# A change to a kernel

A Trainium2 kernel in raw Bass. Each change is traced through the code before it is run; then its result is given, and at the end why.

## The inputs

From the reference program:

~~~python
D_MODEL = 1024
BATCH = 1
SEQ = 512
DEPTH = 1
DEC_BATCH = 8
DEC_SEQ = 1
PAST_LEN = 2048
PAGE_SIZE = 128
N_HEADS = 16
HEAD_DIM = 64
N_KV_HEADS = 4
GROUP = N_HEADS // N_KV_HEADS
WINDOW = 128
BLOCK = 128
ROPE_THETA = 500000.0
ROPE_DIM = HEAD_DIM // 4
Q_WIDTH = N_HEADS * HEAD_DIM
KV_WIDTH = N_KV_HEADS * HEAD_DIM
POOL_WINDOWS = (2, 4, 8, 16)
POOL_GROUPS = 4
POOL_WIDTH = D_MODEL // 2
POOL_GROUP_DIM = POOL_WIDTH // POOL_GROUPS
POOL_STATE = max(POOL_WINDOWS) - 1
N_MEM = 256
MEM_HEADS = 4
MEM_HEAD_DIM = 64
MEM_WIDTH = MEM_HEADS * MEM_HEAD_DIM
N_BRANCHES = 3
IN_SIZES = (Q_WIDTH, KV_WIDTH, KV_WIDTH, POOL_WIDTH, MEM_WIDTH, N_BRANCHES * D_MODEL)
IN_WIDTH = sum(IN_SIZES)
N_EXPERT_GROUPS = 4
EXPERTS_PER_GROUP = 4
N_EXPERTS = N_EXPERT_GROUPS * EXPERTS_PER_GROUP
TOP_K_INNER = 2
D_EXPERT = 512
ALPHA = (2.0 * DEPTH) ** 0.25
BETA = (8.0 * DEPTH) ** -0.25
LN_EPS = 1e-5
kernel_name = 'hybrid_swa_pool_memxattn_hmoe_step'
~~~

The reference program's inputs, by name, type and shape:

~~~text
x_prompt: float32 [1, 512, 1024]
x_sample: float32 [8, 1, 1024]
cache_win_k: float32 [1, 8, 128, 4, 64]
cache_win_v: float32 [1, 8, 128, 4, 64]
state_pool: float32 [1, 8, 15, 512]
cache_mem_k: float32 [1, 8, 256, 4, 64]
cache_mem_v: float32 [1, 8, 256, 4, 64]
mem_prompt: float32 [1, 256, 1024]
w_in: float32 [1, 1024, 5376]
sinks: float32 [1, 16]
w_pool_mix: float32 [1, 4, 128, 128]
pool_scale: float32 [1, 512]
w_mem_k: float32 [1, 1024, 256]
w_mem_v: float32 [1, 1024, 256]
w_branch_a: float32 [1, 1024, 1024]
w_branch_b: float32 [1, 512, 1024]
w_branch_c: float32 [1, 256, 1024]
w_out: float32 [1, 1024, 1024]
ln1_g: float32 [1, 1024]
ln1_b: float32 [1, 1024]
w_group: float32 [1, 1024, 4]
b_group: float32 [1, 4]
w_router: float32 [1, 1024, 4, 4]
b_router: float32 [1, 4, 4]
w_gate: float32 [1, 16, 1024, 512]
w_up: float32 [1, 16, 1024, 512]
w_down: float32 [1, 16, 512, 1024]
ln2_g: float32 [1, 1024]
ln2_b: float32 [1, 1024]
~~~

## The kernel

This version passes the check below. Parts that the changes do not touch are left out, as marked.

~~~python
from contextlib import ExitStack
import concourse.bass as bass
from concourse import mybir
F32 = mybir.dt.float32
F32R = mybir.dt.float32r
I32 = mybir.dt.int32
ALU = mybir.AluOpType
ACT = mybir.ActivationFunctionType
AX = mybir.AxisListType
P = 128
D = 1024
KD = D // P
SEQ, NS = 512, 8
T = SEQ + NS
TH = T // 2
TT = 5
TR = T // TT
NB = SEQ // P
HD, NH, NKV, GRP = 64, 16, 4, 4
# ... lines 20 to 22 left out
PST = 15
NG, EG = 4, 4
NE = NG * EG
DE = 512
CAP = P
NOVER = 8
ALPHA = 2.0 ** 0.25
EPS = 1e-5
# ... lines 31 to 36 left out
MPW = MT // 2 * P
PW = 2048
C_ID, C_ROT, C_COS, C_SIN, C_MASK = 0, 128, 256, 776, 1296
C_POOL, C_UP, C_ONE, C_I4, C_I16, C_B1, C_TOK, C_BM, C_I8, C_END = (
    1552, 1616, 1720, 1848, 1852, 1868, 1884, 1889, 1897, 1905)
NCH = NE + NOVER
G_LT, G_BK, G_CH, G_ROW, G_END = 0, 256, 272, 272 + NCH + 1, 272 + NCH + 1 + CAP
Q_SINK, Q_SINKR, Q_PSC, Q_BIAS, Q_END = 0, 16, 17, 21, 41
def decoder_step(nc, a, o):
    ctx = ExitStack()
    with ctx:
        def sem(name):
            return ctx.enter_context(nc.semaphore(name))
        def at(name, offset, shape, dt=F32):
            return nc.alloc_sbuf_tensor_at(name, shape, dt, offset=offset)
        RING, X, Z, OAL = 16512, 74880, 109120, 142400
        OB, OC, ML, CON, PRM, VV, TAIL = 159040, 175680, 184000, 200640, 208320, 211200, 222464
        SL = MPW * 4
# ... lines 55 to 62 left out
        mhi = at("mhi", Z, [P, 8, T], F32R)
# ... lines 64 to 68 left out
        mlo = at("mlo", ML, [P, 8, T], F32R)
        con = at("con", CON, [P, C_END])
        prm = at("prm", PRM, [P, Q_END])
        wmix = at("wmix", PRM + 192, [P, 4, P])
        wrt = at("wrt", PRM + 192 + 2048, [P, KD, 20])
# ... lines 74 to 110 left out
        wohi = at("wohi", X, [P, KD, D], F32R)
        wolo = at("wolo", OAL, [P, KD, D], F32R)
        hall = at("hall", RING + 2 * SL, [TR, TT, D])
        xrow = [at(f"xrow{s}", RING + 2 * SL + 20480 + s * 4096, [TR, D]) for s in range(2)]
        ht = at("ht", RING + 2 * SL + 28672, [P, KD, TR])
        lng = at("lng", VV, [P, D])
        lnb = at("lnb", VV + 4096, [P, D])
# ... lines 118 to 146 stand in the diff
        dest = at("dest", K0 + 288, [P, NCH], I32)
        wslot = at("wslot", K0 + 384, [P, NCH])
        spare = at("spare", K0 + 480, [P, NCH])
        prow = at("prow", K0 + 576, [P, 1])
# ... lines 151 to 156 stand in the diff
            [RING + SL, RING, HALL + 20480, VV, HALL, HALL + MR] + [X + s * MR for s in range(6)])]
        assert (ZP + 3 + 2 * KD) % 2 == 1
        ehi = [at(f"ehi{s}", X + (6 + s) * MR, [P, PW], F32R) for s in range(3)]
# ... lines 160 to 173 left out
        ps = ctx.enter_context(nc.psum_tensor("ps", [P, 8, 512], F32))
        h_dram = nc.dram_tensor("h_dram", (T, D), F32, kind="Internal").ap()
        f_dram = nc.dram_tensor("f_dram", (T + P, D), F32, kind="Internal").ap()
        ident = con[:, C_ID:C_ID + P]
        upper = con[0:TR, C_UP:C_UP + TR]
        ones = con[0:TR, C_ONE:C_ONE + P]
        id_in, con_in, x_in, m_in = sem("id_in"), sem("con_in"), sem("x_in"), sem("m_in")
# ... lines 181 to 198 left out
        qs_ok, kt_ps, kt_ok, ks_ps = sem("qs_ok"), sem("kt_ps"), sem("kt_ok"), sem("ks_ps")
        sw_ps, sw_act, sw_dve = sem("sw_ps"), sem("sw_act"), sem("sw_dve")
# ... lines 201 to 206 stand in the diff
        ht_ps, ht_out, lg_ps, lg_out = sem("ht_ps"), sem("ht_out"), sem("lg_ps"), sem("lg_out")
        rc_in, rd, gd_ok, dist_ok, r_exp, both_ok, rank_ps, list_ok, over_ok = (sem(n) for n in (
            "rc_in", "rd", "gd_ok", "dist_ok", "r_exp", "both_ok", "rank_ps", "list_ok", "over_ok"))
        slot_ps, slot_ok, wslot_ok = sem("slot_ps"), sem("slot_ok"), sem("wslot_ok")
        eraw_in = [sem(f"eraw_in{s}") for s in range(ER)]
        ehi_ok, elo_ok, e_used = sem("ehi_ok"), sem("elo_ok"), sem("e_used")
        slc_seen = sem("slc_seen")
        slc_ok, xet_ps, xet_hi, xet_lo = (sem(n) for n in ("slc_ok", "xet_ps", "xet_hi", "xet_lo"))
        xe_in, y_sent = [sem(f"xe_in{q}") for q in range(2)], sem("y_sent")
# ... lines 216 to 240 left out
        def both_dims(src, n):
            return src.rearrange("p (a n) -> p a n", a=1).broadcast_to([TR, TT, n])
# ... lines 243 to 246 left out
        block = ctx.enter_context(nc.Block())
        @block.sync
        def _(sp):
# ... lines 250 to 262 left out
            sp.dma_start(con[:, P:C_END], a["consts"][:, P:C_END]).then_inc(con_in, 16)
# ... lines 264 to 269 stand in the diff
            with sp.Fori(1, ZP // 2) as i:
# ... lines 271 to 330 left out
            def expert_piece(n, s, src, first=False):
                if not first:
                    sp.wait_ge(ehi_ok, n + 1 - ER)
                    sp.wait_ge(elo_ok, n + 1 - ER)
                sp.dma_start(eraw[s][:, :], src).then_inc(eraw_in[s], 16)
            wg = a["w_gate"].rearrange("e (p h k) n -> e h p (k n)", h=2, k=4)
            wu = a["w_up"].rearrange("e (p h k) n -> e h p (k n)", h=2, k=4)
            wd = a["w_down"].rearrange("e (p h k) n -> e h p (k n)", h=2, k=2)
            def of(w, e, h):
                return w[bass.ds(e, 1), h].rearrange("a p n -> (a p) n")
            for n in range(2):
# ... lines 342 to 365 stand in the diff
                expert_piece(14 + n, 2 + n, wd[1, n])
# ... lines 367 to 406 left out
        def _(ac):
# ... lines 408 to 447 left out
            def mixed(g):
                ac.wait_ge(mix_ps, g + 1)
                ac.activation(halves(obhi[:, g, :]), pair(g % 2), ACT.Identity,
                              scale=prm[:, Q_PSC + g:Q_PSC + g + 1]).then_inc(mix_hi, 1)
            def memt(k):
# ... lines 453 to 459 stand in the diff
                for k in range(2):
# ... lines 461 to 573 left out
            def wo_split(j):
                n = N_O + j
                split(n, n % 2, PW, 16 * (n // 2 + 1), True,
                      out=wohi[:, 2 * j:2 * j + 2, :].rearrange("p k n -> p (k n)"))
# ... lines 578 to 593 left out
            merge(KD - 1, False)
# ... lines 595 to 616 stand in the diff
                    ac.wait_ge(e_used, n - 2)
                ac.activation(ehi[s % 3][:, :], eraw[s][:, :], ACT.Copy).then_inc(ehi_ok, 1)
# ... lines 619 to 634 left out
            def expert(i, odd, y=True, more=True):
# ... lines 636 to 646 left out
                if more:
# ... lines 648 to 660 stand in the diff
            esplit(4, 4, 16)
            esplit(5, 5, 16)
# ... lines 663 to 674 left out
                y_copy(NE - 2 + q, q, 6 * NE - 2 + 2 * q, 16 * (NE - 3 + q))
# ... lines 676 to 681 stand in the diff
                        xet(c)
# ... lines 683 to 701 left out
        def _(pe):
# ... lines 703 to 752 left out
            for g in range(4):
                for u in range(4):
# ... lines 755 to 761 stand in the diff
# ... lines 762 to 987 left out
            for g, (kind, b, h) in enumerate(groups):
# ... lines 989 to 1022 left out
# ... lines 1023 to 1068 stand in the diff
            for u in range(TT):
                last = pe.matmul(ps[0:TR, 7, (u + 1) * NE:(TT + 1) * NE].rearrange("p (t n) -> p t n", n=NE),
# ... lines 1071 to 1084 stand in the diff
                pe.wait_ge(xe_in[q], arrived)
# ... lines 1086 to 1148 left out
            expert(NE // 2 - 1, 1, more=False)
            hidt(NE - 1)
            down(NE - 1, 6 * NE - 2, (1, 2))
# ... lines 1152 to 1157 stand in the diff
# ... lines 1158 to 1165 left out
        def _(ve):
# ... lines 1167 to 1178 left out
            for k in range(KD):
# ... lines 1180 to 1182 left out
                ve.tensor_tensor(xlo[:, k * T:k * T + SEQ], ps[:, 4 + k % 4, :], xhi[:, k * T:k * T + SEQ].bitcast(F32),
                                 ALU.subtract).then_inc(xt_lo, 1)
            split(1, 1, PW, True)
            with ve.Fori(0, ZP // 2 - 1) as i:
# ... lines 1187 to 1193 stand in the diff
                ve.scalar_tensor_tensor(halves(oblo[:, k, :]), pair(k % 2), prm[:, Q_PSC + k:Q_PSC + k + 1],
                                        halves(obhi[:, k, :].bitcast(F32)), ALU.mult, ALU.subtract).then_inc(mix_lo, 1)
# ... lines 1196 to 1369 left out
            def wo_split(j):
                n = N_O + j
                split(n, n % 2, PW, True, out=wolo[:, 2 * j:2 * j + 2, :].rearrange("p k n -> p (k n)"),
                      hi=wohi[:, 2 * j:2 * j + 2, :].rearrange("p k n -> p (k n)"))
            def merge(i, more, first=False):
# ... lines 1375 to 1379 left out
                ve.tensor_tensor(halves(mval[:, :]), pair(0), halves(gate[0][:, :]), ALU.mult).then_inc(m_step, 1)
                if not more:
# ... lines 1382 to 1387 stand in the diff
                ve.wait_ge(gate_out, 3 * i + 3)
                ve.tensor_tensor(halves(gate[2][:, :]), pair(2), halves(gate[2][:, :]), ALU.mult).then_inc(m_step, 1)
                ve.wait_ge(m_step, 4 * i + 4)
# ... lines 1391 to 1393 left out
                ve.wait_ge(m_hi, i + 1)
                ve.tensor_tensor(mlo[:, bass.ds(i, 1), :].rearrange("p a c -> p (a c)"), mval[:, :],
# ... lines 1396 to 1406 stand in the diff
                ve.wait_ge(step, k + 2)
                ve.bn_aggr(ls[:, 12:14], ls[:, 0:12]).then_inc(step, 1)
                ve.wait_ge(step, k + 3)
                ve.tensor_scalar(ls[:, 14:15], ls[:, 13:14], EPS, None, ALU.add).then_inc(step, 1)
            def factor(n, ls, step, k):
                if n:
                    ve.wait_ge(step, k + n)
                if n == 0:
                    ve.reciprocal(ls[:, 16:17], ls[:, 15:16]).then_inc(step, 1)
                elif n == 1:
                    ve.tensor_scalar(ls[:, 17:18], ls[:, 16:17], ls[:, 16:17], ls[:, 14:15], ALU.mult, ALU.mult)\
                      .then_inc(step, 1)
                elif n == 2:
                    ve.tensor_scalar(ls[:, 19:20], ls[:, 17:18], -0.5, 1.5, ALU.mult, ALU.add).then_inc(step, 1)
                elif n == 3:
                    ve.tensor_scalar(ls[:, 18:19], ls[:, 19:20], ls[:, 16:17], None, ALU.mult).then_inc(step, 1)
# ... lines 1423 to 1464 stand in the diff
            link(ve.scalar_tensor_tensor(gk[:, :, :], gk[:, :, :], 100.0, i4, ALU.mult, ALU.add))
            link(ve.tensor_reduce(gi[:, :], gk[:, :, :], AX.X, ALU.min))
# ... lines 1467 to 1470 left out
            def best(value, index, onehot):
# ... lines 1472 to 1474 left out
                link(ve.tensor_reduce(index[:, :], cd[:, :, :], AX.X, ALU.min))
                link(ve.tensor_tensor(onehot, i16, over(index, NE), ALU.is_equal))
            best(m1, i1, picks[:, 0])
# ... lines 1478 to 1543 stand in the diff
                                 xethi[:, :, :].rearrange("p (a k) c -> p a (k c)", a=2).bitcast(F32), ALU.subtract)\
# ... lines 1545 to 1578 left out
            esplit(4, 4)
            esplit(5, 5)
# ... lines 1581 to 1586 stand in the diff
            expert(NE // 2 - 1, 0)
            expert(NE // 2 - 1, 1, False)
            hidt(NE - 1)
# ... lines 1590 to 1595 stand in the diff
                        xet(c)
# ... lines 1597 to 1641 left out
        def _(gp):
            gp.memset(xhi[:, KD * T:XPAD].bitcast(F32), 0.0).then_inc(pad_zero, 1)
            gp.memset(xlo[:, KD * T:XPAD].bitcast(F32), 0.0).then_inc(pad_zero, 1)
            gp.memset(kodd[:, :, :], 0.0).then_inc(pads, 1)
# ... lines 1646 to 1652 stand in the diff
            gp.wait_ge(st_out, 1)
            count = [0]
            def link(ins):
                count[0] += 1
                ins.then_inc(pool_step, 1)
                gp.wait_ge(pool_step, count[0])
# ... lines 1659 to 1710 left out
            def gather(c):
                q = c % 2
# ... lines 1713 to 1718 stand in the diff
                gp.sem_inc(slc_seen, 1)
# ... lines 1720 to 1736 left out
# ... lines 1737 to 1742 stand in the diff
                        gp.wait_ge(xe_in[0], 16 * j + 16 * (NE // 2))
# ... lines 1744 to 1766 left out
    half = HD // 8
# ... lines 1768 to 1859 left out
    for name, shape in outs.items():
# ... lines 1861 to 1864 left out
~~~

## The check

Each version is built for the chip and then run in the instruction-level simulator with its race detector on. The run must end, and the outputs must be finite and agree with the reference within bounds. A version can fail by a data race, a semaphore race, a deadlock, NaN or inf, wrong values, a read of memory that it has not written, or a refusal by the build. The simulator fills memory that was never written with NaN and refuses most reads of bytes that still belong to an earlier tile.

## Change 1, to the kernel above

~~~diff
--- before.py
+++ after.py
@@ -118,29 +118,33 @@
         lstat = [at(f"lstat{s}", VV + 8192 + s * 128, [P, 32]) for s in range(2)]
         R0 = ML
         K0 = VV + 8448
+        K1 = TAIL + 5120
+        gb16 = at("gb16", TAIL, [2 * KD, P])
+        wgb = at("wgb", K1, [P, 2, KD, 20])
+        brow = at("brow", K1 + 1280, [P, 20])
+        l1stat = [at(f"l1stat{t}", TAIL + t * 96, [P, 24]) for t in range(TT)]
         def rt(name, k, shape, dt=F32):
             return at(name, R0 + k * 320, shape, dt)
-        lg = at("lg", R0, [TR, TT, 20])
+        lg = at("lg", TAIL + 512, [TR, TT, 20])
         gm, gd, gs = rt("gm", 2, [TR, TT]), rt("gd", 3, [TR, TT, 4]), rt("gs", 4, [TR, TT])
         gi, gk = rt("gi", 5, [TR, TT]), rt("gk", 6, [TR, TT, 4])
         em, cd = rt("em", 7, [TR, TT, NE]), rt("cd", 8, [TR, TT, NE])
-        picks = at("picks", R0 + 9 * 320, [TR, 2, TT, NE])
+        picks = at("picks", K1, [TR, 2, TT, NE])
+        rankc = at("rankc", K1 + 640, [TR, TT, NE])
+        tokm = at("tokm", K1 + 1152, [TR, 2, TT])
         both = rt("both", 11, [TR, TT, NE])
         m1, m2, i1, i2 = (rt(n, 12 + k, [TR, TT]) for k, n in enumerate(("m1", "m2", "i1", "i2")))
         w12 = at("w12", K0, [TR, 2, TT])
-        rankb, past = rt("rankb", 16, [TR, TT, NE]), rt("past", 17, [TR, TT, NE])
         picked = at("picked", R0 + 18 * 320, [TR, 2, TT, NE])
         slotf = rt("slotf", 20, [TR, 2, TT])
-        nfull, place = rt("nfull", 21, [TR, 2, TT]), rt("place", 22, [TR, 2, TT])
-        oc, excl, base2, incl = (rt(n, 23 + k, [TR, NE]) for k, n in enumerate(("oc", "excl", "base2", "incl")))
-        ocl = at("ocl", R0 + 27 * 320, [TR, NE, NE])
-        ovf, ovi = rt("ovf", 31, [TR, 8, NE]), at("ovi", R0 + 33 * 320, [TR, 8])
+        oc, excl, incl = (at(n, K1 + 960 + 64 * i, [TR, NE]) for i, n in enumerate(("oc", "excl", "incl")))
+        tots = at("tots", K1 + 1216, [TR, NE])
+        ltri = at("ltri", TAIL + 4096, [TR, NE, NE])
+        ocl = at("ocl", K0 + 1216, [TR, NE, NE])
+        ovf, ovi = at("ovf", K0 + 1216, [TR, 8, NE]), at("ovi", K1 + 1280, [TR, 8])
         rcon = at("rcon", R0 + 34 * 320, [P, G_END])
-        atleast = at("atleast", R0 + 40 * 320, [TR, 2, TT, NCH + 1])
-        chunk = at("chunk", R0 + 44 * 320, [TR, 2, TT, NCH])
-        chunkr = at("chunkr", R0 + 47 * 320, [TR, 2, TT, NCH], F32R)
-        chunkw = at("chunkw", R0 + 40 * 320, [TR, 2, TT, NCH])
-        tokm = at("tokm", R0 + 50 * 320, [TR, 2, TT])
+        chunkr = at("chunkr", R0 + 47 * 320, [TR, 2, TT, NE], F32R)
+        chunkw = at("chunkw", R0 + 40 * 320, [TR, 2, TT, NE])
         rowhot = at("rowhot", TAIL, [TR, 2, TT, CAP], F32R)
         ove = at("ove", K0 + 128, [P, 16], I32)
         slots = at("slots", K0 + 192, [P, NCH], I32)
@@ -151,6 +155,13 @@
         pdiag = at("pdiag", K0 + 640, [P, P])
         eone = at("eone", K0 + 1152, [P, 1])
         MR = 8192
+        B0 = RING + 2 * SL
+        brank, bchunk, bpick = (at(n, B0 + 5120 + 320 * i, [TR, TT, NE]) for i, n in enumerate(("brank", "bchunk", "bpick")))
+        bpicked = at("bpicked", B0 + 6400, [TR, 2, TT, NE])
+        bplace, bidx = (at(n, B0 + 7040 + 64 * i, [TR, 2, TT]) for i, n in enumerate(("bplace", "bidx")))
+        bhot = at("bhot", B0, [TR, 2, TT, CAP], F32R)
+        bon, bonw = (at(n, B0 + 7168 + 320 * i, [TR, 2, TT, NOVER]) for i, n in enumerate(("bon", "bonw")))
+        bonr = at("bonr", B0 + 7808, [TR, 2, TT, NOVER], F32R)
         HALL = RING + 2 * SL
         ER = 12
         eraw = [at(f"eraw{s}", offset, [P, PW]) for s, offset in enumerate(
@@ -201,6 +212,7 @@
         sm_ps, sm_act, sm_dve = sem("sm_ps"), sem("sm_act"), sem("sm_dve")
         prod_ps, gate_out, m_step, m_val, m_hi, m_lo = (sem(n) for n in (
             "prod_ps", "gate_out", "m_step", "m_val", "m_hi", "m_lo"))
+        fold_ps, fold_ok = sem("fold_ps"), sem("fold_ok")
         ln_in, xrow_in = sem("ln_in"), [sem(f"xrow_in{s}") for s in range(2)]
         h_ps, h_sum, h_stat, h_root, h_fac, h_nrm, h_gain, h_done, h_last, h_sent = (sem(n) for n in (
             "h_ps", "h_sum", "h_stat", "h_root", "h_fac", "h_nrm", "h_gain", "h_done", "h_last", "h_sent"))
@@ -264,6 +276,8 @@
             sp.dma_start(prm[:, :], a["params"]).then_inc(con_in, 16)
             sp.dma_start(wmix[:, :, :], a["w_pool_mix"].rearrange("g c d -> c g d")).then_inc(con_in, 16)
             sp.dma_start(wrt[:, :, :], a["w_route"]).then_inc(con_in, 16)
+            for n, w in enumerate(("ln1_g", "ln1_b")):
+                sp.dma_start(gb16[KD * n:KD * n + KD, :], a[w].rearrange("a (k p) -> (a k) p", p=P)).then_inc(con_in, 16)
             sp.wait_ge(xt_lo, KD + 1)
             sp.wait_ge(xt_hi, KD + 1)
             sp.dma_start(pstate[:, :], a["state_pool"].rearrange("b r c -> (b r) c")).then_inc(st_in, 16)
@@ -342,24 +356,23 @@
                 sp.wait_ge(hi_split, N_O + 3 + n)
                 sp.wait_ge(lo_split, N_O + 3 + n)
                 expert_piece(n, n, wg[0, n], True)
-            sp.wait_ge(h_sum, TT)
+            sp.wait_ge(h_sum, TT + 1)
+            sp.dma_start(rcon[:, :], a["route_consts"]).then_inc(rc_in, 16)
             expert_piece(2, 2, wu[0, 0], True)
-            sp.dma_start(rcon[:, :], a["route_consts"]).then_inc(rc_in, 16)
             for n in range(2):
                 expert_piece(6 + n, 6 + n, wu[1, n], True)
+            expert_piece(8, 8, wd[0, 0], True)
             sp.wait_ge(h_done, TT - 1)
             sp.wait_ge(h_last, 2)
+            sp.wait_ge(h_sent, 16 * TT)
             expert_piece(3, 3, wu[0, 1], True)
-            sp.wait_ge(lg_ps, TT)
-            sp.wait_ge(h_sent, 16 * TT)
+            sp.wait_ge(xe_in[0], 16)
             for n in range(2):
                 expert_piece(4 + n, 4 + n, wg[1, n], True)
-            for n in range(2):
-                expert_piece(8 + n, 8 + n, wd[0, n], True)
+            expert_piece(9, 9, wd[0, 1], True)
             expert_piece(10, 10, wg[2, 0], True)
-            sp.wait_ge(slc_seen, 2)
+            expert_piece(11, 11, wg[2, 1], True)
             sp.dma_start(f_dram[0:T, :], h_dram).then_inc(f_init, 16)
-            expert_piece(11, 11, wg[2, 1], True)
             for n in range(2):
                 expert_piece(12 + n, n, wu[2, n])
             for n in range(2):
@@ -453,7 +466,7 @@
                 ac.wait_ge(xt_ps, KD + 2 + k)
                 ac.activation(mthi[:, 2 * k:2 * k + 2, :], ps[:, 4 + k, :].rearrange("p (k m) -> p k m", k=2),
                               ACT.Copy).then_inc(xt_hi, 1)
-            ac.wait_ge(con_in, 64)
+            ac.wait_ge(con_in, 96)
             for n in range(2):
                 for k in range(2):
                     mixed(2 * n + k)
@@ -595,22 +608,31 @@
             wo_split(2)
             wo_split(3)
             def turned(t):
-                ac.wait_ge(ht_ps, t + 1)
-                if t:
+                if t < TT - 1:
+                    ac.wait_ge(ht_ps, t + 1)
+                    if t:
+                        ac.wait_ge(lg_ps, t)
+                    ac.activation(ht[:, :, :].rearrange("p (a k) c -> p a (k c)", a=2), ps[:, 4:6, 0:4 * TR], ACT.Copy)\
+                      .then_inc(ht_out, 1)
+                else:
                     ac.wait_ge(lg_ps, t)
-                ac.activation(ht[:, :, :].rearrange("p (a k) c -> p a (k c)", a=2), ps[:, 4:6, 0:4 * TR], ACT.Copy)\
-                  .then_inc(ht_out, 1)
+                    for q in range(2):
+                        ac.wait_ge(ht_ps, t + q + 1)
+                        ac.activation(ht[:, 4 * q:4 * q + 4, :].rearrange("p k c -> p (k c)"), ps[:, 4 + q, 0:4 * TR],
+                                      ACT.Copy).then_inc(ht_out, 1)
+            def rooted(t):
+                ac.wait_ge(h_stat, 4 * t + 4)
+                ac.activation(l1stat[t][0:TR, 15:16], l1stat[t][0:TR, 14:15], ACT.Sqrt).then_inc(h_root, 1)
             for t in range(TT):
-                ls = lstat[t % 2][0:TR]
-                ac.wait_ge(h_stat, 4 * t + 4)
-                ac.activation(ls[:, 15:16], ls[:, 14:15], ACT.Sqrt).then_inc(h_root, 1)
+                ls = l1stat[t][0:TR]
+                if t < TT - 1:
+                    rooted(t)
+                turned(t)
+                if t == TT - 1:
+                    rooted(t)
                 ac.wait_ge(h_fac, 5 * t + 5)
                 ac.activation(hall[:, t, :], hall[:, t, :], ACT.Identity, bias=ls[:, 20:21], scale=ls[:, 18:19])\
                   .then_inc(h_nrm, 1)
-                if t == 0:
-                    continue
-                turned(t - 1)
-            turned(TT - 1)
             def esplit(n, s, arrived, first=False):
                 ac.wait_ge(eraw_in[s], arrived)
                 if not first:
@@ -648,13 +670,15 @@
                     xet(e + 1)
                 piece(e, 4)
                 piece(e, 5)
-            ac.wait_ge(h_ps, TT)
-            for n in range(3):
-                esplit(n, n, 16, True)
+            ac.wait_ge(h_ps, TT + 1)
+            esplit(0, 0, 16, True)
+            esplit(1, 1, 16, True)
             ac.wait_ge(gd_ok, 1)
             ac.activation(gd[:, :, :], gd[:, :, :], ACT.Exp).then_inc(r_exp, 1)
             ac.wait_ge(dist_ok, 1)
             ac.activation(m2[:, :], m2[:, :], ACT.Exp).then_inc(r_exp, 1)
+            ac.activation(eone[:, :], con[:, C_ONE:C_ONE + 1], ACT.Sigmoid)
+            esplit(2, 2, 16, True)
             xet(0)
             esplit(3, 3, 16)
             gated(0, 2)
@@ -676,6 +700,7 @@
             ac.wait_ge(over_ok, 1)
             n_over = ac.value_load(ove[0:1, 8:9], min_val=0, max_val=NOVER)
             with ac.If(n_over > 0):
+                ac.wait_ge(wslot_ok, 2)
                 with ac.Fori(0, NOVER) as j:
                     with ac.If(j < n_over):
                         n, c = 6 * j + 6 * NE, j + NE
@@ -755,7 +780,7 @@
                     last = pe.transpose(ps[:, 4 + g, u * P:u * P + P],
                                         mtok[:, u % 2, (2 * g + u // 2) * P:(2 * g + u // 2) * P + P], ident)
                 last.then_inc(xt_ps, 1)
-            pe.wait_ge(con_in, 64)
+            pe.wait_ge(con_in, 96)
             for g in range(4):
                 pe.wait_ge(pooled_in, g + 1)
                 if g < 2:
@@ -1023,46 +1048,94 @@
                 last.then_inc(o_ps, 1)
                 sample(g)
             merge(0, range(2, 6), True)
+            pe.wait_ge(con_in, 96)
+            pe.wait_ge(sw_act, 4)
+            pe.wait_ge(sw_dve, 12)
+            pe.transpose(ps[:, 7, 0:2 * KD], gb16[:, :], ident[0:2 * KD, 0:2 * KD]).then_inc(fold_ps, 1)
             with pe.Fori(1, KD) as i:
                 merge(i)
+            pe.wait_ge(fold_ok, 2)
+            for k in range(KD):
+                last = pe.matmul(ps[:, 7, 64:104].rearrange("p (u n) -> p u n", u=2), con[:, C_ONE:C_ONE + P],
+                                 wgb[:, :, k, :], start=k == 0, stop=k == KD - 1)
+            last.then_inc(fold_ps, 1)
+            def block(t, k):
+                for h in range(2):
+                    out = ps[0:TR, 2 * (t % 2) + h, :]
+                    mt = slice(t * TR, t * TR + TR)
+                    pe.matmul(out, mhi[:, k, mt], wohi[:, k, h * 512:h * 512 + 512], start=k == 0, stop=False)
+                    pe.matmul(out, mlo[:, k, mt], wohi[:, k, h * 512:h * 512 + 512], start=False, stop=False)
+                    last = pe.matmul(out, mhi[:, k, mt], wolo[:, k, h * 512:h * 512 + 512], start=False,
+                                     stop=k == KD - 1)
+                if k == KD - 1:
+                    last.then_inc(h_ps, 1)
             def project(t):
-                if t >= 2:
-                    pe.wait_ge(h_sum, t - 1)
+                pe.wait_ge(h_sum, t - 1)
                 for k in range(KD):
-                    if t == 0:
+                    block(t, k)
+            def first_two():
+                pe.wait_ge(m_hi, KD - 1)
+                pe.wait_ge(m_lo, KD - 1)
+                for k in range(KD):
+                    if k % 2 == 0:
                         pe.wait_ge(lo_split, N_O + k // 2 + 1)
-                    for h in range(2):
-                        out = ps[0:TR, 2 * (t % 2) + h, :]
-                        mt = slice(t * TR, t * TR + TR)
+                    if k == KD - 1:
+                        pe.wait_ge(m_hi, KD)
+                        pe.wait_ge(m_lo, KD)
+                    for t in range(2):
+                        if k == 0:
+                            pe.wait_ge(m_step, 4 * (KD - 1) + 1 + t)
+                        block(t, k)
+            def halves_of_last():
+                t = TT - 1
+                mt = slice(t * TR, t * TR + TR)
+                pe.wait_ge(h_sum, t - 1)
+                for h in range(2):
+                    out = ps[0:TR, 2 * (t % 2) + h, :]
+                    for k in range(KD):
+                        if h == 1 and k == KD - 3:
+                            logits(t - 1)
+                            turn(t, 0)
                         pe.matmul(out, mhi[:, k, mt], wohi[:, k, h * 512:h * 512 + 512], start=k == 0, stop=False)
                         pe.matmul(out, mlo[:, k, mt], wohi[:, k, h * 512:h * 512 + 512], start=False, stop=False)
                         last = pe.matmul(out, mhi[:, k, mt], wolo[:, k, h * 512:h * 512 + 512], start=False,
                                          stop=k == KD - 1)
-                last.then_inc(h_ps, 1)
-            def route(t):
-                if t < TT - 1:
-                    pe.wait_ge(h_done, t + 1)
+                    last.then_inc(h_ps, 1)
+                    if h == 0:
+                        logits(t - 2)
+                        turn(t - 1)
+            def turn(t, half=None):
+                if half is None:
+                    pe.wait_ge(h_sum, t + 1)
                 else:
-                    pe.wait_ge(h_last, 2)
+                    pe.wait_ge(h_sum, t + half + 1)
                 if t:
                     pe.wait_ge(ht_out, t)
-                for k in range(KD):
+                for k in range(KD) if half is None else range(4 * half, 4 * half + 4):
                     last = pe.transpose(ps[:, 4 + k // 4, (k % 4) * TR:(k % 4) * TR + TR],
                                         hall[:, t, k * P:k * P + P], ident[0:TR, 0:TR])
                 last.then_inc(ht_ps, 1)
+            def logits(t):
+                if t == 0:
+                    pe.wait_ge(fold_ok, 4)
                 pe.wait_ge(ht_out, t + 1)
                 for k in range(KD):
-                    last = pe.matmul(ps[0:TR, 6, t * 20:t * 20 + 20], ht[:, k, :], wrt[:, k, :],
+                    if t == TT - 1 and k == 4:
+                        pe.wait_ge(ht_out, TT + 1)
+                    last = pe.matmul(ps[0:TR, 6 if t == TT - 2 else 7, t * 20:t * 20 + 20], ht[:, k, :], wrt[:, k, :],
                                      start=k == 0, stop=k == KD - 1)
                 last.then_inc(lg_ps, 1)
-            pe.wait_ge(m_hi, KD)
-            pe.wait_ge(m_lo, KD)
-            project(0)
-            project(1)
-            for t in range(TT):
-                if t + 2 < TT:
-                    project(t + 2)
-                route(t)
+            first_two()
+            turn(0)
+            project(2)
+            logits(0)
+            turn(1)
+            project(3)
+            logits(1)
+            turn(2)
+            halves_of_last()
+            turn(TT - 1, 1)
+            logits(TT - 1)
             pe.wait_ge(both_ok, 1)
             flat = both[:, :, :].rearrange("p t n -> p (t n)")
             pe.matmul(ps[0:TR, 7, 0:TT * NE], upper, flat, start=True, stop=False, skip_group_check=True)
@@ -1071,14 +1144,15 @@
                                  ones[:, 0:TR], both[:, u:u + 1, :].broadcast_to([TR, TT - u, NE]),
                                  start=False, stop=u == TT - 1, skip_group_check=True)
             last.then_inc(rank_ps, 1)
-            pe.wait_ge(list_ok, 2)
             for n in range(2 * TT):
-                last = pe.matmul(ps[:, 6, P:P + NCH], rowhot[:, n // TT, n % TT, :], chunkr[:, n // TT, n % TT, :],
+                if n % TT == 0:
+                    pe.wait_ge(list_ok, n // TT + 1)
+                last = pe.matmul(ps[:, 6, P:P + NE], rowhot[:, n // TT, n % TT, :], chunkr[:, n // TT, n % TT, :],
                                  start=n == 0, stop=n == 2 * TT - 1)
             last.then_inc(slot_ps, 1)
             pe.wait_ge(list_ok, 3)
             for n in range(2 * TT):
-                last = pe.matmul(ps[:, 7, P:P + NCH], rowhot[:, n // TT, n % TT, :].bitcast(F32),
+                last = pe.matmul(ps[:, 7, P:P + NE], rowhot[:, n // TT, n % TT, :].bitcast(F32),
                                  chunkw[:, n // TT, n % TT, :], start=n == 0, stop=n == 2 * TT - 1)
             last.then_inc(slot_ps, 1)
             def xet(c, q, arrived, first=False):
@@ -1152,6 +1226,16 @@
             pe.wait_ge(over_ok, 1)
             n_over = pe.value_load(ove[0:1, 8:9], min_val=0, max_val=NOVER)
             with pe.If(n_over > 0):
+                pe.matmul(ps[:, 7, 3 * P:4 * P], con[:, C_ONE:C_ONE + P], pdiag[:, :], start=True, stop=True)\
+                  .then_inc(slot_ps, 1)
+                pe.wait_ge(list_ok, 4)
+                for n in range(2 * TT):
+                    pe.matmul(ps[:, 7, P:P + NOVER], bhot[:, n // TT, n % TT, :], bonr[:, n // TT, n % TT, :],
+                              start=n == 0, stop=n == 2 * TT - 1)
+                for n in range(2 * TT):
+                    last = pe.matmul(ps[:, 7, 2 * P:2 * P + NOVER], bhot[:, n // TT, n % TT, :].bitcast(F32),
+                                     bonw[:, n // TT, n % TT, :], start=n == 0, stop=n == 2 * TT - 1)
+                last.then_inc(slot_ps, 1)
                 with pe.Fori(0, NOVER) as j:
                     with pe.If(j < n_over):
                         n, c = 6 * j + 6 * NE, j + NE
@@ -1187,7 +1271,7 @@
                 for j in range(2):
                     split(2 * i + j + 2, j, PW)
             split(N_V, 0, PW)
-            ve.wait_ge(con_in, 64)
+            ve.wait_ge(con_in, 96)
             ve.tensor_scalar(nsink[:, :], prm[:, 0:17], -1.0, None, ALU.mult).then_inc(prep, 1)
             for k in range(4):
                 ve.wait_ge(mix_hi, k + 1)
@@ -1382,6 +1466,8 @@
                     wo_split(0)
                 ve.wait_ge(prod_ps, 5 * i + 5)
                 ve.tensor_tensor(halves(gate[1][:, :]), pair(1), halves(gate[1][:, :]), ALU.mult).then_inc(m_step, 1)
+                if not more:
+                    wo_split(1)
                 ve.wait_ge(m_step, 4 * i + 2)
                 ve.tensor_tensor(mval[:, :], mval[:, :], gate[1][:, :], ALU.add).then_inc(m_step, 1)
                 ve.wait_ge(piece_used, 2 * i + N_G + 2)
@@ -1396,11 +1482,20 @@
                                  mhi[:, bass.ds(i, 1), :].rearrange("p a c -> p (a c)").bitcast(F32),
                                  ALU.subtract).then_inc(m_lo, 1)
             merge(0, True, True)
+            ve.wait_ge(fold_ps, 1)
+            for n in range(2):
+                ve.tensor_tensor(wgb[:, n, :, :], wrt[:, :, :],
+                                 ps[:, 7, KD * n:KD * n + KD].rearrange("p (k a) -> p k a", a=1).broadcast_to([P, KD, 20]),
+                                 ALU.mult).then_inc(fold_ok, 1)
             with ve.Fori(1, KD - 1) as i:
                 merge(i, True)
             merge(KD - 1, False)
-            for j in range(1, 4):
+            for j in range(2, 4):
                 wo_split(j)
+            ve.wait_ge(fold_ps, 2)
+            ve.scalar_tensor_tensor(wrt[:, :, :], ps[:, 7, 64:84].rearrange("p (a n) -> p a n", a=1).broadcast_to([P, KD, 20]),
+                                    -1.0 / D, wgb[:, 0, :, :], ALU.mult, ALU.add).then_inc(fold_ok, 1)
+            ve.tensor_tensor(brow[:, :], ps[:, 7, 84:104], prm[:, Q_BIAS:Q_BIAS + 20], ALU.add).then_inc(fold_ok, 1)
             def spread(x, ls, step, k):
                 for h in range(2):
                     ve.bn_stats(ls[:, 6 * h:6 * h + 6], x[:, 512 * h:512 * h + 512]).then_inc(step, 1)
@@ -1423,42 +1518,67 @@
                 else:
                     ve.tensor_scalar(ls[:, 20:21], ls[:, 12:13], ls[:, 18:19], -1.0, ALU.mult, ALU.mult)\
                       .then_inc(step, 1)
-            for t in range(TT):
-                ve.wait_ge(xrow_in[t % 2], 16 * (t // 2 + 1) + 16 * (t == TT - 1))
+            count = [0]
+            def link(ins):
+                count[0] += 1
+                ins.then_inc(rd, 1)
+                ve.wait_ge(rd, count[0])
+            def logit(t):
+                ve.wait_ge(lg_ps, max(t + 1, TT - 2))
+                if t == TT - 1:
+                    ve.wait_ge(h_fac, 5 * t + 4)
+                count[0] += 1
+                ve.scalar_tensor_tensor(lg[:, t, :], ps[0:TR, 6 if t == TT - 2 else 7, 20 * t:20 * t + 20], l1stat[t][0:TR, 18:19], brow[0:TR, :],
+                                        ALU.mult, ALU.add).then_inc(rd, 1)
+            def summed(t, cols):
+                ve.scalar_tensor_tensor(hall[:, t, cols], xrow[t % 2][:, cols], ALPHA,
+                                        ps[0:TR, 2 * (t % 2):2 * (t % 2) + 2, :].rearrange("p a n -> p (a n)")[:, cols],
+                                        ALU.mult, ALU.add).then_inc(h_sum, 1)
+            def stats(x, ls, h):
+                ve.bn_stats(ls[:, 6 * h:6 * h + 6], x[:, 512 * h:512 * h + 512]).then_inc(h_stat, 1)
+            for t in range(TT - 1):
+                ve.wait_ge(xrow_in[t % 2], 16 * (t // 2 + 1))
                 ve.wait_ge(h_ps, t + 1)
-                ve.scalar_tensor_tensor(hall[:, t, :], xrow[t % 2][:, :], ALPHA,
-                                        ps[0:TR, 2 * (t % 2):2 * (t % 2) + 2, :].rearrange("p a n -> p (a n)"),
-                                        ALU.mult, ALU.add).then_inc(h_sum, 1)
+                summed(t, slice(0, D))
+                if t == 0:
+                    for c in range(2):
+                        ve.tensor_scalar(tokm[:, c, :], con[0:TR, C_TOK:C_TOK + TT], float(-T), None, ALU.add)
                 ve.wait_ge(h_sum, t + 1)
-                if t >= 2:
-                    ve.wait_ge(h_nrm, t - 1)
-                spread(hall[:, t, :], lstat[t % 2][0:TR], h_stat, 4 * t)
+                spread(hall[:, t, :], l1stat[t][0:TR], h_stat, 4 * t)
                 ve.wait_ge(h_root, t + 1)
                 for n in range(5):
-                    factor(n, lstat[t % 2][0:TR], h_fac, 5 * t)
-            x = hall[:, TT - 1, :]
-            ve.wait_ge(ln_in, 32)
-            ve.wait_ge(h_nrm, TT)
-            ve.tensor_tensor(x, x, lng[0:TR, :], ALU.mult).then_inc(h_last, 1)
-            ve.wait_ge(h_last, 1)
-            ve.tensor_tensor(x, x, lnb[0:TR, :], ALU.add).then_inc(h_last, 1)
+                    factor(n, l1stat[t][0:TR], h_fac, 5 * t)
+            t = TT - 1
+            x, ls = hall[:, t, :], l1stat[t][0:TR]
+            ve.wait_ge(xrow_in[t % 2], 16 * (t // 2 + 1) + 16)
+            for h in range(2):
+                ve.wait_ge(h_ps, t + h + 1)
+                summed(t, slice(512 * h, 512 * h + 512))
+                ve.wait_ge(h_sum, t + h + 1)
+                stats(x, ls, h)
+                if h == 0:
+                    for n in range(TT - 2):
+                        logit(n)
+            ve.wait_ge(h_stat, 4 * t + 2)
+            ve.bn_aggr(ls[:, 12:14], ls[:, 0:12]).then_inc(h_stat, 1)
+            ve.wait_ge(h_stat, 4 * t + 3)
+            ve.tensor_scalar(ls[:, 14:15], ls[:, 13:14], EPS, None, ALU.add).then_inc(h_stat, 1)
+            logit(TT - 2)
+            ve.wait_ge(h_root, t + 1)
+            for n in range(4):
+                factor(n, ls, h_fac, 5 * t)
+            factor(4, ls, h_fac, 5 * t)
+            logit(TT - 1)
+            ve.wait_ge(rd, count[0])
             def esplit(n, s, first=False):
                 ve.wait_ge(ehi_ok, n + 1)
                 if not first:
                     ve.wait_ge(e_used, n - 2)
                 ve.tensor_tensor(elo[s % 3][:, :], eraw[s][:, :], ehi[s % 3][:, :].bitcast(F32), ALU.subtract)\
                   .then_inc(elo_ok, 1)
-            count = [0]
-            def link(ins):
-                count[0] += 1
-                ins.then_inc(rd, 1)
-                ve.wait_ge(rd, count[0])
             def over(x, n):
                 return x[:, :].rearrange("p (t a) -> p t a", a=1).broadcast_to([TR, TT, n])
             i4, i16 = both_dims(con[0:TR, C_I4:C_I4 + 4], 4), both_dims(con[0:TR, C_I16:C_I16 + 16], 16)
-            ve.wait_ge(lg_ps, TT)
-            link(ve.tensor_tensor(lg[:, :, :], ps[0:TR, 6, 0:20 * TT].rearrange("p (t n) -> p t n", t=TT),
-                                  both_dims(prm[0:TR, Q_BIAS:Q_BIAS + 20], 20), ALU.add))
             link(ve.tensor_reduce(gm[:, :], lg[:, :, 0:4], AX.X, ALU.max))
             ve.tensor_tensor(gd[:, :, :], lg[:, :, 0:4], over(gm, 4), ALU.subtract).then_inc(gd_ok, 1)
             link(ve.tensor_tensor(gk[:, :, :], lg[:, :, 0:4], over(gm, 4), ALU.is_lt))
@@ -1478,66 +1598,93 @@
             link(ve.scalar_tensor_tensor(em[:, :, :], picks[:, 0], NEG, em[:, :, :], ALU.mult, ALU.add))
             best(m2, i2, picks[:, 1])
             ve.tensor_tensor(both[:, :, :], picks[:, 0], picks[:, 1], ALU.add).then_inc(both_ok, 1)
+            ve.wait_ge(ln_in, 32)
+            ve.wait_ge(h_nrm, TT)
+            ve.tensor_tensor(x, x, lng[0:TR, :], ALU.mult).then_inc(h_last, 1)
+            ve.wait_ge(h_last, 1)
+            ve.tensor_tensor(x, x, lnb[0:TR, :], ALU.add).then_inc(h_last, 1)
+            def wider(x, n):
+                return x.rearrange("p c (t a) -> p c t a", a=1).broadcast_to([TR, x.shape[1], TT, n])
+            def along(x, n, c=2):
+                return x.rearrange("p (c t n) -> p c t n", c=1, t=1).broadcast_to([TR, c, TT, n])
+            def twice(x):
+                return x[:, :, :].rearrange("p (a t) n -> p a t n", a=1).broadcast_to([TR, 2, TT, NE])
+            ve.wait_ge(rank_ps, 1)
+            rank = ps[0:TR, 7, 0:TT * NE].rearrange("p (t n) -> p t n", t=TT)
+            total = ps[0:TR, 7, TT * NE:TT * NE + NE]
+            link(ve.tensor_tensor(picked[:, :, :, :], picks[:, :, :, :],
+                                  rank.rearrange("p (a t) n -> p a t n", a=1).broadcast_to([TR, 2, TT, NE]), ALU.mult))
+            link(ve.tensor_reduce(slotf[:, :, :], picked[:, :, :, :], AX.X, ALU.add))
+            ve.tensor_tensor(chunkr[:, :, :, :], picks[:, :, :, :], wider(tokm[:, :, :], NE), ALU.mult)
+            ve.wait_ge(rc_in, 16)
+            row = rcon[0:TR, G_ROW:G_ROW + CAP]
+            for c in range(2):
+                ve.tensor_tensor(rowhot[:, c:c + 1, :, :], along(row, CAP, 1), wider(slotf[:, c:c + 1, :], CAP),
+                                 ALU.is_equal).then_inc(list_ok, 1)
             ve.tensor_tensor(m2[:, :], m2[:, :], m1[:, :], ALU.subtract).then_inc(dist_ok, 1)
-            esplit(0, 0, True)
-            ve.wait_ge(rc_in, 16)
-            for c in range(2):
-                ve.tensor_scalar(tokm[:, c, :], con[0:TR, C_TOK:C_TOK + TT], float(-T), None, ALU.add)
-            ve.tensor_tensor(pdiag[:, :], ident, rcon[:, G_ROW:G_ROW + CAP], ALU.mult)
+            link(ve.tensor_tensor(pdiag[:, :], ident, rcon[:, G_ROW:G_ROW + CAP], ALU.mult))
+            link(ve.tensor_reduce(prow[:, :], pdiag[:, :], AX.X, ALU.add))
+            ve.wait_ge(slot_ps, 1)
+            found = ps[:, 6, P:P + NE]
+            ve.tensor_scalar(slots[:, 0:NE], found, -1.0, float(T), ALU.min, ALU.add).then_inc(slot_ok, 1)
+            link(ve.tensor_scalar(spare[:, 0:NE], found, 0.0, prow[:, 0:1], ALU.is_ge, ALU.mult))
+            ve.scalar_tensor_tensor(dest[:, 0:NE], found, float(T), spare[:, 0:NE], ALU.add, ALU.add).then_inc(slot_ok, 1)
             ve.wait_ge(r_exp, 2)
             link(ve.tensor_reduce(gs[:, :], gd[:, :, :], AX.X, ALU.add))
             link(ve.tensor_scalar(m1[:, :], m2[:, :], 1.0, ALPHA, ALU.add, ALU.mult))
             link(ve.tensor_tensor(m1[:, :], m1[:, :], gs[:, :], ALU.mult))
-            ve.wait_ge(rank_ps, 1)
-            rank = ps[0:TR, 7, 0:TT * NE].rearrange("p (t n) -> p t n", t=TT)
-            total = ps[0:TR, 7, TT * NE:TT * NE + NE]
-            ve.reciprocal(w12[:, 0, :], m1[:, :])
-            ve.tensor_reduce(prow[:, :], pdiag[:, :], AX.X, ALU.add)
-            ve.tensor_tensor(rankb[:, :, :], rank, both_dims(con[0:TR, C_B1:C_B1 + NE], NE), ALU.add)
-            link(ve.tensor_scalar(oc[:, :], total, float(CAP), None, ALU.is_gt))
-            for m in range(2, TT):
-                link(ve.scalar_tensor_tensor(oc[:, :], total, float(CAP * m), oc[:, :], ALU.is_gt, ALU.add))
-            link(ve.tensor_tensor(ocl[:, :, :], oc[:, :].rearrange("p (a e) -> p a e", a=1).broadcast_to([TR, NE, NE]),
-                                  rcon[0:TR, G_LT:G_LT + NE * NE].rearrange("p (a e) -> p a e", a=NE), ALU.mult))
-            link(ve.tensor_reduce(excl[:, :], ocl[:, :, :], AX.X, ALU.add))
-            link(ve.scalar_tensor_tensor(base2[:, :], excl[:, :], float(CAP), rcon[0:TR, G_BK:G_BK + NE],
-                                         ALU.mult, ALU.add))
-            link(ve.scalar_tensor_tensor(past[:, :, :], rank, float(CAP), both_dims(base2[0:TR, :], NE),
-                                         ALU.is_ge, ALU.mult))
-            link(ve.tensor_tensor(past[:, :, :], past[:, :, :], rankb[:, :, :], ALU.add))
-            link(ve.tensor_tensor(picked[:, :, :, :], picks[:, :, :, :],
-                                  past[:, :, :].rearrange("p (a t) n -> p a t n", a=1).broadcast_to([TR, 2, TT, NE]),
-                                  ALU.mult))
-            link(ve.tensor_reduce(slotf[:, :, :], picked[:, :, :, :], AX.X, ALU.add))
-            def wider(x, n):
-                return x[:, :, :].rearrange("p c (t a) -> p c t a", a=1).broadcast_to([TR, 2, TT, n])
-            def along(x, n):
-                return x.rearrange("p (c t n) -> p c t n", c=1, t=1).broadcast_to([TR, 2, TT, n])
-            link(ve.tensor_tensor(atleast[:, :, :, :], wider(slotf, NCH + 1), along(rcon[0:TR, G_CH:G_CH + NCH + 1], NCH + 1),
-                                  ALU.is_ge))
-            link(ve.tensor_reduce(nfull[:, :, :], atleast[:, :, :, 1:NCH + 1], AX.X, ALU.add))
-            link(ve.scalar_tensor_tensor(place[:, :, :], nfull[:, :, :], -float(CAP), slotf[:, :, :], ALU.mult, ALU.add))
-            ve.tensor_tensor(rowhot[:, :, :, :], along(rcon[0:TR, G_ROW:G_ROW + CAP], CAP), wider(place, CAP),
-                             ALU.is_equal).then_inc(list_ok, 1)
-            link(ve.tensor_tensor(chunk[:, :, :, :], atleast[:, :, :, 0:NCH], atleast[:, :, :, 1:NCH + 1], ALU.subtract))
-            ve.tensor_tensor(chunkr[:, :, :, :], chunk[:, :, :, :], wider(tokm, NCH), ALU.mult).then_inc(list_ok, 1)
+            link(ve.reciprocal(w12[:, 0, :], m1[:, :]))
             link(ve.tensor_tensor(w12[:, 1, :], m2[:, :], w12[:, 0, :], ALU.mult))
-            ve.tensor_tensor(chunkw[:, :, :, :], chunk[:, :, :, :], wider(w12, NCH), ALU.mult).then_inc(list_ok, 1)
-            ve.wait_ge(slot_ps, 1)
-            found = ps[:, 6, P:P + NCH]
-            ve.tensor_scalar(slots[:, :], found, -1.0, float(T), ALU.min, ALU.add).then_inc(slot_ok, 1)
-            link(ve.tensor_scalar(spare[:, :], found, 0.0, prow[:, 0:1], ALU.is_ge, ALU.mult))
-            ve.scalar_tensor_tensor(dest[:, :], found, float(T), spare[:, :], ALU.add, ALU.add).then_inc(slot_ok, 1)
+            link(ve.tensor_copy(rankc[:, :, :], rank))
+            link(ve.tensor_copy(tots[:, :], total))
+            ve.tensor_tensor(chunkw[:, :, :, :], picks[:, :, :, :], wider(w12[:, :, :], NE), ALU.mult).then_inc(list_ok, 1)
+            esplit(0, 0, True)
+            ve.wait_ge(slot_ps, 2)
+            ve.tensor_copy(wslot[:, 0:NE], ps[:, 7, P:P + NE]).then_inc(wslot_ok, 1)
+            link(ve.tensor_copy(ltri[:, :, :], rcon[0:TR, G_LT:G_LT + NE * NE].rearrange("p (a e) -> p a e", a=NE)))
             esplit(1, 1, True)
-            ve.wait_ge(slot_ps, 2)
-            ve.tensor_copy(wslot[:, :], ps[:, 7, P:P + NCH]).then_inc(wslot_ok, 1)
             esplit(2, 2, True)
-            link(ve.tensor_tensor(incl[:, :], excl[:, :], oc[:, :], ALU.add))
-            link(ve.tensor_tensor(ovf[:, :, :], con[0:TR, C_I8:C_I8 + 8].rearrange("p (j a) -> p j a", a=1).broadcast_to([TR, 8, NE]),
-                                  incl[:, :].rearrange("p (a e) -> p a e", a=1).broadcast_to([TR, 8, NE]), ALU.is_ge))
-            link(ve.tensor_reduce(ovi[:, :], ovf[:, :, :], AX.X, ALU.add))
-            link(ve.tensor_scalar(ove[0:TR, 0:8], ovi[:, :], float(NE - 1), None, ALU.min))
-            ve.tensor_copy(ove[0:TR, 8:9], incl[:, NE - 1:NE]).then_inc(over_ok, 1)
+            def overflow_count():
+                link(ve.tensor_scalar(oc[:, :], tots[:, :], float(CAP), None, ALU.is_gt))
+                for m in range(2, TT):
+                    link(ve.scalar_tensor_tensor(oc[:, :], tots[:, :], float(CAP * m), oc[:, :], ALU.is_gt, ALU.add))
+                link(ve.tensor_tensor(ocl[:, :, :], oc[:, :].rearrange("p (a e) -> p a e", a=1).broadcast_to([TR, NE, NE]),
+                                      ltri[:, :, :], ALU.mult))
+                link(ve.tensor_reduce(excl[:, :], ocl[:, :, :], AX.X, ALU.add))
+                link(ve.tensor_tensor(incl[:, :], excl[:, :], oc[:, :], ALU.add))
+                link(ve.tensor_tensor(ovf[:, :, :],
+                                      con[0:TR, C_I8:C_I8 + 8].rearrange("p (j a) -> p j a", a=1).broadcast_to([TR, 8, NE]),
+                                      incl[:, :].rearrange("p (a e) -> p a e", a=1).broadcast_to([TR, 8, NE]), ALU.is_ge))
+                link(ve.tensor_reduce(ovi[:, :], ovf[:, :, :], AX.X, ALU.add))
+                link(ve.tensor_scalar(ove[0:TR, 0:8], ovi[:, :], float(NE - 1), None, ALU.min))
+                ve.tensor_copy(ove[0:TR, 8:9], incl[:, NE - 1:NE]).then_inc(over_ok, 1)
+            def overflow_lists():
+                link(ve.tensor_scalar(bchunk[:, :, :], rankc[:, :, :], float(CAP), None, ALU.is_ge))
+                for m in range(2, TT):
+                    link(ve.scalar_tensor_tensor(bchunk[:, :, :], rankc[:, :, :], float(CAP * m), bchunk[:, :, :], ALU.is_ge,
+                                                 ALU.add))
+                link(ve.scalar_tensor_tensor(brank[:, :, :], bchunk[:, :, :], float(-CAP), rankc[:, :, :], ALU.mult, ALU.add))
+                link(ve.tensor_tensor(bpicked[:, :, :, :], picks[:, :, :, :], twice(brank), ALU.mult))
+                link(ve.tensor_reduce(bplace[:, :, :], bpicked[:, :, :, :], AX.X, ALU.add))
+                link(ve.tensor_tensor(bpick[:, :, :], bchunk[:, :, :],
+                                      excl[:, :].rearrange("p (t n) -> p t n", t=1).broadcast_to([TR, TT, NE]), ALU.add))
+                link(ve.scalar_tensor_tensor(bpick[:, :, :], bchunk[:, :, :], 1.0, bpick[:, :, :], ALU.is_ge, ALU.mult))
+                link(ve.tensor_tensor(bpicked[:, :, :, :], picks[:, :, :, :], twice(bpick), ALU.mult))
+                link(ve.tensor_reduce(bidx[:, :, :], bpicked[:, :, :, :], AX.X, ALU.add))
+                link(ve.tensor_scalar(bidx[:, :, :], bidx[:, :, :], -1.0, None, ALU.add))
+                link(ve.tensor_tensor(bon[:, :, :, :], along(con[0:TR, C_I8:C_I8 + NOVER], NOVER), wider(bidx[:, :, :], NOVER),
+                                      ALU.is_equal))
+                ve.tensor_tensor(bonr[:, :, :, :], bon[:, :, :, :], wider(tokm[:, :, :], NOVER), ALU.mult)
+                ve.tensor_tensor(bonw[:, :, :, :], bon[:, :, :, :], wider(w12[:, :, :], NOVER), ALU.mult)
+                ve.wait_ge(slot_ps, 3)
+                ve.tensor_tensor(bhot[:, :, :, :], along(ps[0:TR, 7, 3 * P:4 * P], CAP), wider(bplace[:, :, :], CAP),
+                                 ALU.is_equal).then_inc(list_ok, 1)
+                ve.wait_ge(slot_ps, 4)
+                found, cols = ps[:, 7, P:P + NOVER], slice(NE, NCH)
+                ve.tensor_scalar(slots[:, cols], found, -1.0, float(T), ALU.min, ALU.add)
+                ve.tensor_copy(wslot[:, cols], ps[:, 7, 2 * P:2 * P + NOVER]).then_inc(wslot_ok, 1)
+                link(ve.tensor_scalar(spare[:, cols], found, 0.0, prow[:, 0:1], ALU.is_ge, ALU.mult))
+                ve.scalar_tensor_tensor(dest[:, cols], found, float(T), spare[:, cols], ALU.add, ALU.add).then_inc(slot_ok, 1)
             def xet(c):
                 ve.wait_ge(xet_hi, c + 1)
                 ve.tensor_tensor(xetlo[:, :, :].rearrange("p (a k) c -> p a (k c)", a=2), ps[:, 4:6, :],
@@ -1581,6 +1728,7 @@
             hidden(0, 4, True)
             xet(1)
             expert(0, 1)
+            overflow_count()
             with ve.Fori(1, NE // 2 - 1) as i:
                 expert(i, 0)
                 expert(i, 1)
@@ -1590,6 +1738,7 @@
             ve.wait_ge(over_ok, 1)
             n_over = ve.value_load(ove[0:1, 8:9], min_val=0, max_val=NOVER)
             with ve.If(n_over > 0):
+                overflow_lists()
                 with ve.Fori(0, NOVER) as j:
                     with ve.If(j < n_over):
                         n, c = 6 * j + 6 * NE, j + NE
@@ -1646,7 +1795,7 @@
             gp.memset(qsp[:, :, :, :, :], 0.0)
             gp.memset(cqp[:, :, :, :], 0.0).then_inc(pads, 1)
             gp.memset(mkt[:, :, :], 0.0).then_inc(pads, 1)
-            gp.wait_ge(con_in, 64)
+            gp.wait_ge(con_in, 96)
             gp.wait_ge(xt_hi, KD + 1)
             gp.wait_ge(xt_lo, KD + 1)
             gp.wait_ge(z_out, ZU + 4)
@@ -1713,6 +1862,8 @@
                 if c >= 2:
                     gp.wait_ge(xe_in[q], 16 * (c // 2))
                     gp.wait_ge(xet_ps, c - 1)
+                if c == 1:
+                    gp.wait_ge(xe_in[0], 16)
                 gp.indirect_dma_start(out=xe[q][:, :], out_offset=None, in_=h_dram,
                                       in_offset=bass.IndirectOffsetOnAxis(ap=slots[:, c:c + 1], axis=0))\
                   .then_inc(xe_in[q], 16)
@@ -1737,6 +1888,7 @@
             gp.wait_ge(over_ok, 1)
             n_over = gp.value_load(ove[0:1, 8:9], min_val=0, max_val=NOVER)
             with gp.If(n_over > 0):
+                gp.wait_ge(slot_ok, 3)
                 with gp.Fori(0, NOVER) as j:
                     with gp.If(j < n_over):
                         c = j + NE
~~~

### Trace

1. Hunks, in order.
- Allocations: `gb16`, `l1stat[0..4]`, `lg`, `ltri` at TAIL; `wgb`, `brow`, `picks`, `rankc`, `tokm`, `oc/excl/incl`, `tots`, `ovi` at K1; `ocl`, `ovf` at K0+1216; overflow buffers at B0.
- New semaphores `fold_ps`, `fold_ok`. Two more DMAs on `con_in`; waits go from 64 to 96.
- SP: expert loads reordered, waits on `h_sum` 6, `h_sent`, `xe_in[0]`.
- ACT: `turned` before the normalisation, split last tile, `eone` Sigmoid, `wslot_ok` 2.
- PE: gb16 transpose into bank 7, fold matmul, `first_two`, `halves_of_last`, `turn`, `logits` in banks 7 and 6, NE-wide slot matmuls, overflow matmuls.
- DVE: fold, `logit`, `summed`, new slot code, `overflow_count`, `overflow_lists`.
- Pool: `con_in` 96, two extra waits.

2. Addresses. TAIL = 222464. `gb16` is [16,128] fp32, bytes TAIL..+512. `l1stat[t]` lies at TAIL+96t, up to +480, over `gb16`. `lg` is TAIL+512..912, `ltri` TAIL+4096..5120, `rowhot` TAIL..+5120 (2·5·128·4). K1 = 227584. `wgb` takes 2·8·20·4 = 1280 bytes, `brow` ends at K1+1360 = 228944, under 229376 (224 KiB). K0 = 219648; `ocl` spans 220864..221888, below TAIL. The space fits.

3. `con_in`. Printed DMAs: con, prm, wmix, wrt, two into gb16: 6·16 = 96. Every printed wait is 96, the full count. The Trainium skill, "DMA: Bandwidth & Descriptors", says only a full count proves landing; that holds here.

4. gb16 transpose. It writes `ps[:, 7, 0:16]` after `sw_act` 4 and `sw_dve` 12. Earlier readers of bank 7 and earlier users of TAIL are in left-out lines. DVE waits `fold_ps` 1, reads one PSUM input, increments `fold_ok` to 2. PE waits `fold_ok` 2 before the fold matmul rewrites bank 7, so the read is finished. The moving operand `wgb[:, :, k, :]` is [128,2,20], output 40 columns: shapes agree, both fp32.

5. `brow` and `wrt`. DVE waits `fold_ps` 2, writes `wrt` and `brow` (`fold_ok` 3, 4). `logits(0)` waits `fold_ok` 4 before reading `wrt` and writing bank 7. The arithmetic: column sum of g·W times −1/D subtracts a constant from every row of g·W, so the product with raw h equals (h − mean)·gW; scaling by rstd and adding b·W + bias reproduces the old logits.

6. `hall[:, t, :]`: does the transpose precede the in-place normalisation? `turn(t)` waits `h_sum` t+1 and increments `ht_ps`. ACT runs `turned(t)`, which waits `ht_ps` t+1, before normalising. For t = 4, `ht_ps` 5 and 6 are both awaited. Pool's gain step follows `h_nrm` in left-out lines. Ordered.

7. Banks 4 and 5. `turn(t)` waits `ht_out` t. `turn(4,0)`: `h_sum` 5, `ht_out` 4, writes bank 4. `turn(4,1)`: `h_sum` 6, writes bank 5 while ACT may copy bank 4, a different bank. `logits(4)` waits `ht_out` 5, then 6 at k = 4. `ht` is rewritten only after `lg_ps` t.

8. Logit banks. `logit(0..2)` wait `lg_ps` 3, after `logits(2)`. `logits(3)` goes to bank 6. Does `logits(4)` write bank 7 while DVE reads it? It follows `turn(4,1)`, which waits `h_sum` 6, raised by `summed` h = 1, issued after `logit(0..2)` on DVE. The Trainium skill, "PSUM — Partial Sum Buffer", gives the VectorE queue as strict FIFO; the later increment closes this. The rank matmul waits `both_ok`, after `ve.wait_ge(rd, count[0])`. The slot matmul into bank 6 follows `list_ok` 1, well after `logit(3)`.

9. Deadlock check of the last tile. PE: h = 0 block gives `h_ps` 5; `logits(2)` needs `ht_out` 3; `turn(3)` needs `h_sum` 4; `logits(3)` needs `ht_out` 4, from `turned(3)` needing `h_stat` 16, `ht_ps` 4, `lg_ps` 3, all available. `turn(4,0)` needs `h_sum` 5 from `h_ps` 5. DVE `logit(3)` needs `lg_ps` 4, then `h_root` 5; ACT reaches `rooted(4)` after `ht_ps` 6, which needs `h_sum` 6 and the `ht_out` 4 already counted. `h_stat` ends at 16+2+2 = 20 as awaited. No cycle.

10. `first_two`. Tile 0 writes banks 0–1 after `m_step` 29, the `pair(0)` read of merge 7. Tile 1 writes banks 2–3 after `m_step` 30, the `pair(1)` read. `project(2)` waits `h_sum` 1. The `pair(2)` read (32nd increment) precedes `m_lo` 8, awaited before `turn(0)`. `wo_split(1)` on DVE needs ACT's split, in left-out lines.

11. `tokm` over `wgb`. `tokm` is K1+1152..1192, inside `wgb[:, 1]` (K1+640..1280). It is written at t = 0 after `fold_ps` 2, so PE has read `wgb`. DVE's later read is `wgb[:, 0]` only, bytes 0..640. `chunkr` reads `tokm` after many links. `picks` over `wgb[:, 0]` is written far later.

12. `rowhot` over `l1stat` and `lg`. ACT's last read of `l1stat[4]` is the normalisation; DVE waits `h_nrm` 5 before `rowhot`. `lg` readers are linked DVE operations. `ltri` overwrites the tail of `rowhot` after `slot_ps` 2, when PE is done with it.

13. Same-engine neighbours on DVE. The Trainium skill, "VectorE: DVE Perf Modes", warns that consecutive operations need a semaphore for read-after-write. `chunkr` has no increment, but the next `rowhot` operation raises `list_ok` 1. `m2` subtract: `m1`, `m2` come from linked reduces. `m1` is rewritten after `r_exp` 2, which follows `dist_ok`. `logit(4)` reads column 18 after `h_fac` 24, while `factor(4)` writes column 20. `picks` reads follow links. `chunkw` reads `w12` after links. `gd` Exp follows `gd_ok`.

14. Bank 7 after ranking. `rankc` and `tots` are copied with links before `list_ok` 3, which gates the second slot matmul. Ranks of 128 or more match no `row` value, so those tokens fall to the overflow path.

15. SP and eraw slots. `rcon` (ML+10880) overlies `mlo`; it loads after `h_sum` 6, when all projection matmuls are complete. Slot 8 is X+16384, inside `wohi`, same wait. Slot 3 is VV..VV+8192, over `lng`/`lnb`, after `h_last` 2. Slots 4, 5 (HALL, HALL+8192) wait `h_sent` and `xe_in[0]` 16; the gather follows `slot_ok`, after `logits(4)`. Slot 2 at HALL+20480 covers `xrow`, ending where `ht` begins. Does the delay block anything? `esplit(3)` to `esplit(5)`, and `esplit(9)` onward, wait on loads that depend on `h_last`, raised before the rank step, and gather 0, needing no expert piece. What sits under slots 9–11 versus `ehi`/`elo`, and the removed `slc_seen` wait, are left out.

16. `overflow_count` after `expert(0, 1)` writes `ocl` at K0+1216, past `eone` (K0+1152..1156); other tenants are not printed. `ovi` replaces the dead `brow`. `over_ok` reaches 1 with a matching wait. Inside the If, `slot_ps` 3, 4, `list_ok` 4, `wslot_ok` 2 and `slot_ok` 3 match their increments. The B0 buffers overlie slot 4, used by late expert pieces; its last DVE reader, the split of piece 88, is covered by DVE's wait for `hidt_hi` 16 in `hidt(NE - 1)`, which follows PE's wait for `elo_ok`, and ACT's copy precedes that split through `ehi_ok`.

17. Weighing. No printed line gives a certain fault. The riskiest new access is `logits(4)` writing bank 7 after DVE's `logit(0..2)` reads, closed by `pe.wait_ge(h_sum, t + half + 1)`. Residual risk lies in the aliasing at TAIL and bank 7 against left-out attention code, which would show as a data race. The forecast is a pass.

Verdict before the run: it passes the check (chance of passing: 62 in 100).

### Result

The version passed the check. It also gave the right result on a Trainium2 chip.

## Why change 1 passed

A near version failed with a data race:

~~~text
PsumBankConflict: PSUM bank conflict (core 0): PE WRITE(ps) and the earlier DVE READ(ps) both use PSUM bank 7, partitions 0-31, and nothing orders them: the earlier instruction is DVE instruction #401 and engine PE is only synchronized with DVE instructions through #400.
Prior Instruction I-5469 : DVE TensorCopy out=[dt.float32@rankc_138_set:[[80, 104], [1, 80]]] in=[dt.float32@ps_set+3584:[[4096, 104], [1, 80]]]  update:S[rd]++1
[cut]
~~~

From that version to this one:

~~~diff
--- before.py
+++ after.py
@@ -1636,7 +1636,7 @@
             link(ve.reciprocal(w12[:, 0, :], m1[:, :]))
             link(ve.tensor_tensor(w12[:, 1, :], m2[:, :], w12[:, 0, :], ALU.mult))
-            ve.tensor_tensor(chunkw[:, :, :, :], picks[:, :, :, :], wider(w12[:, :, :], NE), ALU.mult).then_inc(list_ok, 1)
             link(ve.tensor_copy(rankc[:, :, :], rank))
             link(ve.tensor_copy(tots[:, :], total))
+            ve.tensor_tensor(chunkw[:, :, :, :], picks[:, :, :, :], wider(w12[:, :, :], NE), ALU.mult).then_inc(list_ok, 1)
             esplit(0, 0, True)
             ve.wait_ge(slot_ps, 2)
~~~

The version reuses PSUM bank 7 for the rank result and then for the second slot matmul, `ps[:, 7, P:P + NE]`, which PE starts after `pe.wait_ge(list_ok, 3)`. DVE still has to read `rank` (columns 0..80) and `total` (columns 80..96) from that bank into `rankc` and `tots`.

The columns differ from 128..144, but the rule is per bank. The Trainium skill, "PSUM — Partial Sum Buffer", states that two engines on one bank and quadrant collide even at disjoint columns.

`list_ok` reaches 1 and 2 on the two `rowhot` writes and 3 on the `chunkw` multiply. In the passing version that multiply stands after `link(ve.tensor_copy(rankc[:, :, :], rank))` and `link(ve.tensor_copy(tots[:, :], total))`. Each link waits on `rd`, so both reads have completed before the third increment can fire.

In the near version the `chunkw` line stood before both copies, so `list_ok` 3 covered neither. The message matches: a DVE TensorCopy into `rankc`, reading `ps_set+3584` (7·512, bank 7), is DVE instruction #401, while PE is synchronized only through #400. The PE write is cut from the message; the DVE instruction just before that copy in the near version is the `chunkw` multiply, which raises `list_ok` to 3, and PE's first write to bank 7 after that wait is the second slot matmul. No chip run of the near version is shown.

The trace in hindsight. Step 14 decided it: `rankc` and `tots` are copied with links before `list_ok` 3, the exact order the near version lacked. Two details are false, neither deciding. Step 12 calls the `lg` readers linked, but the `gd` subtract reads `lg` and raises `gd_ok` without a link; the linked DVE operations after it stand before the `rowhot` write. Step 15 calls what lies under slots 9–11 left out, but the printed offsets put slot 9 inside `wohi`, slots 10 and 11 over `mhi`, all loaded after `h_sum` 6, and `ehi` starts at X+49152, where slot 11 ends. Step 17 ranked `logits(4)` as the riskiest access, while the near failure lay at the access of step 14. Steps 4, 6, 10, 15 and 16 rested on left-out lines: earlier users of bank 7 and TAIL, Pool's gain step, ACT's split for `wo_split(1)`, the place of `elo`, the removed `slc_seen` wait, other tenants at K0+1216. The pass settles these for the simulator on this input. No message shows whether the `n_over > 0` branch of step 16 ran.

To carry over. When a PSUM bank is handed back to PE through a counting semaphore, find the instruction that raises the awaited count and check that it follows every DVE read of that bank, including reads of other columns. Copies added to save a result for later use are such reads.
